# A change to a kernel

A Trainium2 kernel in raw Bass. Each change is traced through the code before it is run; then its result is given, and at the end why.

## The inputs

From the reference program:

~~~python
D_MODEL = 1024
BATCH = 1
SEQ = 512
DEPTH = 1
GRID_W = 64
N_Q_HEADS = 16
N_KV_HEADS = 4
HEAD_DIM = 64
ROPE_THETA = 10000.0
Q_BLOCK = 128
SSD_EXPAND = 2
D_INNER = SSD_EXPAND * D_MODEL
SSD_HEAD_DIM = 64
N_SSD_HEADS = D_INNER // SSD_HEAD_DIM
N_SSD_GROUPS = 4
D_STATE = 128
D_CONV = 5
CHUNK = 128
D_FF = 4 * D_MODEL
EPS = 1e-6
ATTN_Q_DIM = N_Q_HEADS * HEAD_DIM
ATTN_KV_DIM = N_KV_HEADS * HEAD_DIM
CONV_DIM = D_INNER + 2 * N_SSD_GROUPS * D_STATE
D_IN_PROJ = ATTN_Q_DIM + 2 * ATTN_KV_DIM + CONV_DIM + D_INNER + 2 * N_SSD_HEADS + 2 * D_MODEL
DEPTH_2 = 2
N_A = max(1, DEPTH_2 // 2)
N_B = DEPTH_2 - N_A
D_RNN = 1280
RNN_BLOCKS = 10
RNN_BW = D_RNN // RNN_BLOCKS
CONV_WIDTH = 4
LRU_C = 8.0
N_HEADS = 8
QK_NOPE = 128
QK_ROPE = 64
V_DIM = 128
KV_RANK = 256
Q_RANK = 384
ATTN_SCALE = (QK_NOPE + QK_ROPE) ** -0.5
_drawn_inputs = setup_inputs
def setup_inputs(seed=0):
    out = dict(first_inputs(seed))
    for name, value in second_inputs(seed + 1).items():
        if name != "x":
            out[name + "_2"] = value
    return out
def setup_inputs(seed=0):
    import zlib
    import numpy as np
    out = dict(_drawn_inputs(seed))
    spreads = {}
    factors = {'norm1_w': 8.0,
     'norm2_w': 5.822,
     'q_norm_w': 8.0,
     'k_norm_w': 8.0,
     'conv_b': 8.0,
     'ssd_D': 8.0,
     'ssd_norm_w': 8.0,
     'norm_a_2': 4.027,
     'b_rg_2': 8.0,
     'b_ig_2': 8.0,
     'norm_kv_2': 8.0,
     'kv_norm_2': 8.0,
     'norm_b_2': 8.0,
     'q_norm_2': 8.0,
     'final_norm_2': 2.839}
    for name, (base, spread) in spreads.items():
        noise = np.random.default_rng([zlib.crc32(name.encode()), seed]).standard_normal(out[name].shape)
        drawn = base * np.exp(spread * noise) if base else spread * noise
        out[name] = __import__('jax').numpy.asarray(drawn.astype(out[name].dtype))
    for name, factor in factors.items():
        out[name] = (out[name] * factor).astype(out[name].dtype)
    return out
~~~

## The kernel

This version passes the check below. Parts that the changes do not touch are left out, as marked.

~~~python
from contextlib import ExitStack
import concourse.bass as bass
from concourse import mybir
F32 = mybir.dt.float32
F32R = mybir.dt.float32r
BF16 = mybir.dt.bfloat16
ALU = mybir.AluOpType
ACT = mybir.ActivationFunctionType
AX = mybir.AxisListType.X
P = 128
D_MODEL, SEQ = 1024, 512
N_Q, N_KV, HD = 16, 4, 64
# ... lines 13 to 19 left out
KT = D_MODEL // P
FOLDED = 2 * N_SSD
NCH = SEQ // P
# ... lines 23 to 40 left out
_PRM = [("norm1", KT), ("norm2", KT), ("qn", 1), ("kn", 1), ("cw", 5 * 24), ("cb", 24), ("ssdD", PAIRS),
        ("ssdn", PAIRS), ("na", KT), ("cw2", 4 * RT), ("cb2", RT), ("brg", RT), ("big", RT), ("lam", RT),
        ("nkv", KT), ("kvn", CKT), ("nb", KT), ("qn2", CQT), ("fin", KT), ("bada", 6 * KT), ("c", KT)]
# ... lines 44 to 182 left out
NORMS = ([("n1", KT), ("ssd", PAIRS)] + [(name, 1) for name in QK] + [("n2", KT), ("na", KT), ("nkv", KT), ("ckv", CKT), ("cq", CQT), ("fin", KT)])
# ... lines 184 to 187 left out
TOKEN_NORMS = [name for name, _ in NORMS if name not in QK_AT]
ROOT_AT = {name: j for j, name in enumerate(TOKEN_NORMS)}
POOLED = {"ssd": PAIRS - 1, "n2": KT - 2, "na": KT - 1, "nkv": KT - 1, "fin": KT - 2}
# ... lines 191 to 230 left out
def build(nc, d):
    with ExitStack() as ctx:
# ... lines 233 to 248 left out
        xF = sb("x_stream", [P, KT, SEQ])
# ... lines 250 to 270 left out
        ident = r32(ident_r[:, :])
        identb, mask_kq, mask_qk = (cstb[:, i * P:(i + 1) * P] for i in range(3))
        def col(name, i=0, n=1):
            a = PCOL[name][0] + i
            return prm[:, a:a + n]
# ... lines 276 to 346 left out
        bank = [ctx.enter_context(nc.psum_tensor(f"bank{i}", [P, SEQ], F32)) for i in range(8)]
        PST = CB = bank[2]
        XT, STF, STB, YP = bank[3:7]
        M, S, OP = bank[3:5], bank[5:7], bank[7]
# ... lines 351 to 359 left out
        HALF_SUMS, HALF_ROWS = (bank[2], bank[7]), (bank[2], bank[4])
# ... lines 361 to 364 left out
        s_in, s_rates, tap_done, s_x, s_rope, s_x2, s_out = sem("inputs_in"), sem("rates_in"), sem("conv_first_tap"), [sem(f"x_in{b}") for b in range(2)], sem("rope_in"), sem("x_again"), sem("out_done")
# ... lines 366 to 370 left out
        vec_prep = sem("vector_prep")
        ada_in, ada2_in = ([sem(f"{n}{b}") for b in range(w)] for n, w in (("ada_in", KT), ("ada2_in", 2)))
        ada_acc, ada_red, mod_ready = sem("ada_added"), sem("ada_reduced"), sem("mod_ready")
        c_th, c_ready = sem("silu_c"), sem("silu_c_ready")
# ... lines 375 to 377 left out
        rows_ready, rows_kept, qk_std, qk_inv = sem("rstd_rows"), sem("rstd_rows_kept"), sem("qk_std"), sem("qk_rstd")
# ... lines 379 to 395 left out
        k_ready, q_ready, fills = sem("k_ready"), sem("q_ready"), sem("fills")
        swapped, rot_step, rope_done = sem("halves_swapped"), sem("rotation_product"), sem("roped")
        turned = sem("pair_turned")
        qk_done, exp_done, pv_done, o_ev = sem("scores"), sem("probs"), sem("pv"), sem("attn_out")
        mx_done, mx_red, rows_done, row_ready = sem("max_scores"), sem("max_taken"), sem("max_row"), sem("max_row_in_q")
        mrg = sem("merged")
        lam_e, lam_l = sem("lam_exp"), sem("lam_ln")
        c20, rg_th, ig_th, t2_done, xbi_done, s_done, xbs_done = (sem(n) for n in (
            "conv2_first", "rg_tanh", "ig_tanh", "tanh_half", "gated_x", "sqrt_done", "gated_x_scaled"))
        xb_scaled, gt_scaled = sem("xb_scaled"), sem("gt_scaled")
        p_ready, a_exp, am1_done, a_full = (sem(n) for n in ("decay_variance", "decay", "decay_minus_one", "decay_full"))
        g_th = sem("gate_tanh")
        ck_x = sem("c_normed")
        kr_ready, kn_hi, qr_ready, qn_hi, gh_th = (sem(n) for n in (
            "krope", "kn_hi", "qrope", "qn_hi", "gate2_tanh"))
        qk2, top2_taken, shift2_ready, exp2, normed2, turned2, by_key2, pv2, yb = (sem(n) for n in (
            "scores2", "max2_taken", "shift2", "probs2", "probs2_normed", "probs2_turned", "probs2_by_key", "pv2", "attn2_gated"))
        fin_ready = sem("final_ready")
        lat_scaled, gh_scaled = sem("latent_scaled"), sem("gate2_scaled")
        rope2_in = sem("rope2_in")
        def wait_tile(eng, name):
            eng.wait_ge(gemm_done, TILES[name][0] + 1)
        def wait_evac(eng, name):
            b, used = BANK_OF[name]
            eng.wait_ge(evac[b], used + 1)
        def gb(name):
            return bank[BANK_OF[name][0]]
        def inc_evac(ins, name):
            ins.then_inc(evac[BANK_OF[name][0]], 1)
        def by_token(norm):
            return roots[:, NCH * ROOT_AT[norm]:NCH * (ROOT_AT[norm] + 1)]
        def probs_of(h):
            if h % 2 == 0:
                return PT
            return PT_odd if h // 2 < NCH else qF[:, 0:NCH, :]
# ... lines 431 to 436 stand in the diff
            return by_token("fin")[:, half * NCH // 2:(half + 1) * NCH // 2]
        block = ctx.enter_context(nc.Block())
        @block.sync
        def _(sp):
            for n, dst in (("prm", prm), ("cst", cst), ("cstb", cstb)):
                sp.dma_start(dst[:, :], d[n]).then_inc(s_in, 16)
            for half in range(2):
                k = slice(half * KT // 2, (half + 1) * KT // 2)
                sp.dma_start(xF[:, k, :], d["x"][:, k, :]).then_inc(s_x[half], 16)
            for p in range(KT):
                sp.dma_start(piece[p][:, :, :], d["ada"][p].rearrange("p (k n) -> p k n", k=2)).then_inc(ada_in[p], 16)
                if p == KT // 2:
                    sp.dma_start(raw[0][:, :], d["ws"][0]).then_inc(w_in[0], 16)
            for s in range(1, RAW_RING):
                sp.dma_start(raw[s][:, :], d["ws"][s]).then_inc(w_in[s], 16)
            sp.dma_start(tbc[:, :], d["tb"].partition_broadcast(P)).then_inc(s_rates, 16)
            whole = (N_SLABS - RAW_RING + 1) // RAW_RING * RAW_RING
            with sp.Fori(RAW_RING, whole, RAW_RING) as s0:
                for b in range(RAW_RING):
                    sp.wait_ge(lo_done, s0 + (b - RAW_RING + 1))
                    sp.dma_start(raw[b][:, :], d["ws"][bass.ds(s0 + b, 1)].rearrange("o p n -> (o p) n"))\
                        .then_inc(w_in[b], 16)
            for s in range(whole, N_SLABS):
# ... lines 460 to 470 stand in the diff
            def fill_attention():
                parts = [(r32(kH[g][HD:HD + 1, :]), 1.0) for g in range(N_KV)]
                for n, (part, value) in enumerate(parts):
                    nc.gpsimd.memset(part, value).then_inc(fills, 1)
                    pool.wait_ge(fills, n + 1)
            def add_square(norm, k):
                n, step = STAT_AT[norm][0] + k, POOL_AT[norm] + k - 1
                pool.wait_ge(sq_ready, n + 1)
                if k == 1:
                    at = list(POOLED).index(norm)
                    pool.wait_ge(stat_mm, SUM_AT[list(POOLED)[at - 1] if at else "n1"])
                    first = sq[(n - 1) % 2]
                else:
                    pool.wait_ge(sq_added, step)
                    first = sq_sum
                nc.gpsimd.tensor_tensor(sq_sum[:, :], first[:, :], sq[n % 2][:, :], ALU.add).then_inc(sq_added, 1)
            squares = {}
            for i in range(1, PAIRS - 1):
                squares.setdefault(slab_of((between(i + 1) or [("so", N_GROUPS - 1, 0)])[0]) + (AHEAD + 1 if i + 1 in LATE_ROUND else 4), []).append(("ssd", i))
            for norm, kind in (("n2", "wo"), ("na", "m2"), ("nkv", "oa"), ("fin", "ob")):
                for m in range(1, POOLED[norm]):
                    tile = (kind, FQ - 1, m) if kind == "m2" else (kind, 1, m) if kind == "oa" else (kind, m)
                    squares.setdefault(min((TILES[tile][1] + TILES[tile][2] - 1) // BPS + RING, N_SLABS), []).append((norm, m))
            def rotate(name):
                j = QK_AT[name]
                pool.wait_ge(s_rope, 16)
                pool.wait_ge(swapped, j + 1)
                if j:
                    pool.wait_ge(rope_done, j)
                nc.gpsimd.tensor_tensor(t[3][:, :], t[j % 2][:, :], rope1[:, 0, :], ALU.mult).then_inc(rot_step, 1)
                nc.gpsimd.tensor_tensor(t[2][:, :], t[2][:, :], rope1[:, 1, :], ALU.mult).then_inc(rot_step, 1)
            def mask_exponents(i):
                for dd in range(2):
                    half, sign = Dm[:, 2 * dd:2 * dd + 2, :].rearrange("p r (c l) -> p (r c) l", c=NCH), 1 - 2 * dd
# ... lines 505 to 531 left out
                nc.gpsimd.tensor_tensor(halves[1][:, :, 1, :], halves[0][:, :, 1, :], r32(halves[1][:, :, 0, :]), ALU.subtract)\
                    .then_inc(lo_done, 1)
            def low(n, done):
                b = n % RING
                pool.wait_ge(hi_done, done)
                nc.gpsimd.tensor_tensor(wlo[b][:, :], raw[n % RAW_RING][:, :], r32(whi[b][:, :]), ALU.subtract)\
                    .then_inc(lo_done, 1)
            fill_at = slab_of(("so", N_GROUPS - 1, KT - 1))
            folded = range(slab_of(("dt",)), slab_of(("dt",)) + KT // BPS)
            stops = sorted({0, folded.stop, fill_at, *summed, *turns, *squares, *masked_at, N_SLABS} - {n for n in (*turns, *squares) if n > N_SLABS})
            for s, end in zip(stops, stops[1:]):
                for name in turns.get(s, ()):
                    rotate(name)
                for i in masked_at.get(s, ()):
                    mask_exponents(i)
                for norm, k in squares.get(s, ()):
                    add_square(norm, k)
                for h in summed.get(s, ()):
                    add_chunks(h)
                    if h == 5:
                        rotate(QK[-1])
                if s == fill_at:
                    pool.wait_ge(lo_done, s)
                    pool.wait_ge(rdyB, PAIRS)
                    fill_attention()
                turns_of_ring = (end - s) // POOL_TURN
                if turns_of_ring > 1:
                    with pool.Fori(s, s + turns_of_ring * POOL_TURN, POOL_TURN) as s0:
                        for j in range(POOL_TURN):
                            low(s + j, s0 + (j + 1))
                    s += turns_of_ring * POOL_TURN
                for n in range(s, end):
                    if n in folded:
                        fold_low(n)
                    else:
# ... lines 567 to 572 stand in the diff
            A = nc.scalar.activation
            state = {"hi": 0}
            def hi_upto(s):
                while state["hi"] <= min(s, N_SLABS - 1):
                    n = state["hi"]
                    act.wait_ge(w_in[n % RAW_RING], 16 * (n // RAW_RING + 1))
                    if n >= RING:
                        act.wait_ge(gemm_done, LAST_TILE.get(n - RING, 0) + 1)
                    A(whi[n % RING][:, :], raw[n % RAW_RING][:, :], ACT.Copy).then_inc(hi_done, 1)
                    state["hi"] += 1
            def tile_in(name):
                hi_upto(slab_of(name) + AHEAD)
                wait_tile(act, name)
            def square(norm, k, src, scale=1.0):
                n = STAT_AT[norm][0] + k
                if n >= 2:
                    who, steps = SQ_USED[n - 2]
                    act.wait_ge({"pe": stat_mm, "pool": sq_added, "ve": n1_added}[who], steps)
                A(sq[n % 2][:, :], src, ACT.Square, scale=scale).then_inc(sq_ready, 1)
            def root(norm, scale):
                act.wait_ge(stat_mm, SUM_AT[norm])
                A(by_token(norm), PST[:, 0:NCH], ACT.Sqrt, bias=eps, scale=scale).then_inc(std_ready, 1)
            def keep_rows(norm, out):
                act.wait_ge(rows_ready, ROOT_AT[norm] + 1)
                A(out[:, :], PST[:, :], ACT.Copy).then_inc(rows_kept, 1)
            act.wait_ge(s_in, 48)
            act.wait_ge(vec_prep, 1)
            A(cth, col("c", 0, KT), ACT.Tanh, scale=0.5).then_inc(c_th, 1)
            for k in range(KT):
                if k % (KT // 2) == 0:
                    act.wait_ge(s_x[k // (KT // 2)], 16)
                square("n1", k, xF[:, k, :])
            root("n1", 1.0 / D_MODEL)
            def keep_mod_rows(n):
                act.wait_ge(mod_sum, n + 1)
                if n == 0:
                    ins = A(scale_rows, SCALE_ROWS[:, 0:ROW_W], ACT.Copy)
                else:
                    if n == 3:
                        act.wait_ge(mod_turned, 1)
                    ins = A(shift_rows[n - 1], SHIFT_ROWS[(n - 1) % 2][:, 0:P], ACT.Copy)
                ins.then_inc(mod_kept, 1)
            keep_mod_rows(0)
            for q in range(N_PARTS):
# ... lines 617 to 620 left out
                for k in range(q * PART_KT, (q + 1) * PART_KT):
                    act.wait_ge(nfull, k + 1)
                    A(aH[:, k, :], xF[:, k, :], ACT.Identity, bias=modc[:, k:k + 1]).then_inc(hiA, 1)
# ... lines 624 to 633 left out
            def gate_early(name):
                tile_in(name)
                inc_evac(A(ga_early[:, name[1], :], gb(name)[:, :], ACT.Tanh, scale=0.5), name)
            def z_act(i):
# ... lines 638 to 640 left out
                A(zth[i % 2], gb(("z", i))[:, :], ACT.Tanh, scale=0.5).then_inc(z_th, 1)
            wait_tile(act, ("dt",))
            inc_evac(A(dtF, gb(("dt",))[:, :], ACT.Copy), ("dt",))
# ... lines 644 to 652 left out
            def first_tap(name):
# ... lines 654 to 657 left out
                A(t[q % 2][:, :], gb(name)[:, :], ACT.Identity, scale=cwh[:, 2 * 24 + i:2 * 24 + i + 1],
# ... lines 659 to 664 left out
            A(csF, YP[0:R2, :], ACT.Copy).then_inc(cs_sb, 1)
# ... lines 666 to 681 left out
            def gated_high(i):
                act.wait_ge(yz_ready, i + 1)
                A(bH[:, i % KT, :], t_yz[i % 2], ACT.Copy, scale=w05[:, i:i + 1]).then_inc(hiB, 1)
                square("ssd", i, t_yz[i % 2], 0.5)
            for i in range(PAIRS):
                g = i // PPG
                if i % PPG == 0:
                    act.wait_ge(bt_done, g + 1)
                    A(BT[:, :, :], STB[:, :], ACT.Copy).then_inc(bt_ev, 1)
# ... lines 691 to 706 left out
                A(XS[2][:, :, :], XT[:, :], ACT.Copy).then_inc(x_kept, 1)
# ... lines 708 to 732 left out
            def qk_copy(name):
# ... lines 734 to 738 left out
                inc_evac(A(t[j % 2][:, :], gb(name)[:, :], ACT.Copy, scale=col(name[0] + "n")), name)
# ... lines 740 to 748 left out
            def max_row(h):
                act.wait_ge(rows_done, h + 1)
                A(qL[h % Q_RING][HD:HD + 1, :], ROW[0:1, :], ACT.Copy, scale=-1.0).then_inc(row_ready, 1)
            for n, name in enumerate(QK):
# ... lines 753 to 765 left out
                if n == KVT:
                    for c in range(NCH):
# ... lines 768 to 770 left out
                        inc_evac(A(vv[:, c, :, :], gb(("v", c))[:, 0:N_KV * HD].rearrange("p (g d) -> p g d", g=N_KV),
                                   ACT.Copy), ("v", c))
            def round_pair(u):
                act.wait_ge(o_ev, u + 1)
                A(bH[:, u, :], OQ[u % 2][:, :], ACT.Copy).then_inc(hiB, 1)
            def spread_inverse(u):
# ... lines 777 to 781 left out
                A(t[4 + u % 2][:, :].rearrange("p (i d) -> p i d", d=HD),
                  inv_sum[:, :, None].broadcast_to([P, 2 * NCH, HD]), ACT.Copy).then_inc(inverse_spread, 1)
            def keep_inverse(u):
                act.wait_ge(inverse_turned, SCANNED + u + 1)
                A(t[4 + u % 2][:, :], SUMS[:, :], ACT.Copy).then_inc(inverse_kept, 1)
            def query_high(h):
# ... lines 788 to 793 left out
                for rows in (own, other):
                    A(qHH[b][rows, :], qF[own, u, :], ACT.Copy).then_inc(q_high, 1)
            qk_root(QK[-1])
            for h in range(N_Q):
                u = h // 2
                for c in range(NCH):
# ... lines 800 to 804 left out
                    A(probs_of(h)[:, c, :], S[n % 2][:, :], ACT.Exp, scale=HD ** -0.5).then_inc(exp_done, 1)
# ... lines 806 to 841 left out
            def keep_sums(j):
                act.wait_ge(mod_sum, 1 + N_PARTS + j)
                A(sums_row[:, :], ADA[:, :], ACT.Copy).then_inc(mod_kept, 1)
# ... lines 845 to 848 left out
            for m in range(KT):
                if m >= 2:
                    act.wait_ge(mrg, m - 1)
                if m >= N_EARLY:
                    tile_in(("ga", m))
                    inc_evac(A(t[m % 2][:, :], gb(("ga", m))[:, :], ACT.Tanh, scale=0.5), ("ga", m))
                tile_in(("gs", m))
                inc_evac(A(t[2 + m % 2][:, :], gb(("gs", m))[:, :], ACT.Tanh, scale=0.5), ("gs", m))
# ... lines 857 to 861 left out
                A(cH[:, m, :], t[4 + m % 2][:, :], ACT.Copy, scale=0.5).then_inc(hiC, 1)
# ... lines 863 to 865 left out
            act.dma_start(xF[:, :, :], d["x"]).then_inc(s_x2, 16)
            for m in range(KT):
# ... lines 868 to 871 left out
                square("n2", m, xF[:, m, :])
# ... lines 873 to 878 left out
            for f in range(FQ):
# ... lines 880 to 887 left out
                for m in range(KT):
                    hi_upto(slab_of(("m2", f, m)) + AHEAD)
                    if f == FQ - 1:
                        wait_evac(act, ("m2", f, m))
                        A(aH[:, m, :], xF[:, m, :], ACT.Copy, scale=col("na", m)).then_inc(hiA, 1)
                        square("na", m, xF[:, m, :])
# ... lines 894 to 896 left out
            def conv_first(n):
# ... lines 898 to 901 left out
                A(xacc[n % XB][:, :], gb(("xb", n))[:, :], ACT.Identity, scale=col("cw2", 3 * RT + n),
                  bias=col("cb2", n)).then_inc(c20, 1)
            def conv_hi(n):
# ... lines 905 to 907 left out
                A(xH[n % XB][:, :], xacc[n % XB][:, :], ACT.Copy).then_inc(hiX, 1)
            def gates(n):
# ... lines 910 to 914 left out
                inc_evac(A(t[2][:, :], gb(("rg", n))[:, :], ACT.Tanh, scale=0.5, bias=hbr[:, n:n + 1]), ("rg", n))
# ... lines 916 to 918 left out
                inc_evac(A(t[4 + n % 2][:, :], gb(("ig", n))[:, :], ACT.Tanh, scale=0.5,
                           bias=hbr[:, RT + n:RT + n + 1]), ("ig", n))
                wait_evac(act, ("rg", n))
                A(t2[:, n, :], t[2][:, :], ACT.Tanh, scale=nsp[:, n:n + 1], bias=nsp[:, n:n + 1]).then_inc(t2_done, 1)
                if n:
                    act.wait_ge(am1_done, n)
                A(t[3][:, :], t[2][:, :], ACT.Exp, scale=nsp2[:, n:n + 1], bias=nsp2[:, n:n + 1]).then_inc(a_exp, 1)
            def roots(first, count):
                for n in range(first, first + count):
# ... lines 928 to 934 left out
                    A(root_v[n % 2][:, :], t[n % 2][:, :], ACT.Sqrt, scale=-0.25).then_inc(s_done, 1)
                for n in range(first, first + count):
                    A(t2[:, n, :], t2[:, n, :], ACT.Identity, bias=ones[:, 0:1]).then_inc(a_full, 1)
            def gate_tanh(n):
# ... lines 939 to 942 left out
                A(sil[n % 2][:, :], gb(("gt", n))[:, :], ACT.Tanh, scale=0.5).then_inc(g_th, 1)
            def gate_hi(n):
                wait_evac(act, ("gt", n))
                dst, ev = (bH[:, n, :], hiB) if n < KT else (yH[n - KT][:, :], hiY)
                A(dst, yF[:, :], ACT.Copy, scale=0.5).then_inc(ev, 1)
# ... lines 948 to 970 left out
            for m in range(KT):
                hi_upto(slab_of(("oa", 1, m)) + AHEAD)
                wait_evac(act, ("oa", 1, m))
                A(aH[:, m, :], xF[:, m, :], ACT.Copy, scale=col("nkv", m)).then_inc(hiA, 1)
                square("nkv", m, xF[:, m, :])
# ... lines 976 to 980 left out
            for k in range(KT):
# ... lines 982 to 985 left out
                A(bH[:, k, :], xF[:, k, :], ACT.Copy, scale=col("nb", k)).then_inc(hiB, 1)
            def latent(norm, kind, tiles, n0):
                for i in range(tiles):
# ... lines 989 to 993 left out
                    inc_evac(A(ckf[:, i, :], gb((kind, i))[:, :], ACT.Copy), (kind, i))
# ... lines 995 to 998 left out
            for i in range(CKT):
                act.wait_ge(ck_x, i + 1)
                A(ckH[:, i, :], t[i % 2][:, :], ACT.Copy).then_inc(hiK, 1)
# ... lines 1002 to 1004 left out
            def gate_tanh2(h):
# ... lines 1006 to 1009 left out
                A(G[h % 3][:, :], gb(("gh", h))[:, :], ACT.Tanh, scale=0.5).then_inc(gh_th, 1)
            def values_in(g):
                for c in range(NCH):
                    name = ("vh", g, c)
                    tile_in(name)
                    inc_evac(A(vm[:, c, :, :], gb(name)[:, :], ACT.Copy), name)
            def key_hi(h):
                tile_in(("kn", h))
                A(knH[h % 2][:, :], gb(("kn", h))[:, :], ACT.Copy).then_inc(kn_hi, 1)
            def query_hi(h):
                tile_in(("qn", h))
                A(qnH[h % 2][:, :], gb(("qn", h))[:, :], ACT.Copy).then_inc(qn_hi, 1)
            def exponentials(h):
                b = h % 2
                for n, c in enumerate(BY_SIZE, NCH * h):
                    keys = (c + 1) * P
                    act.wait_ge(shift2_ready, n + 1)
                    A(S2[c][:, 0:keys], S2[c][:, 0:keys], ACT.Exp, bias=shift2[b][:, c:c + 1], scale=SCALE2,
                      accum_out=sum2[b][:, c:c + 1]).then_inc(exp2, 1)
            def keep_by_key(h):
                for j in range(NCH):
                    act.wait_ge(turned2, NCH * h + j + 1)
                    A(PT2[:, j, j * P:SEQ], S2[j][:, j * P:SEQ], ACT.Copy).then_inc(by_key2, 1)
            def round_head(h):
                act.wait_ge(yb, h + 1)
                A(aH[:, h, :], t[2][:, :], ACT.Copy, scale=0.5).then_inc(hiA, 1)
            for i in range(CQT):
                act.wait_ge(ck_x, CKT + i + 1)
                A(cqH[:, i, :], t[i % 2][:, :], ACT.Copy).then_inc(hiK, 1)
# ... lines 1039 to 1043 left out
            act.wait_ge(tap_done, FIRST_ROPE + 1)
            for rows in (slice(0, QK_ROPE), slice(QK_ROPE, P)):
                A(qrHH[0][rows, :], t[0][0:QK_ROPE, :], ACT.Copy).then_inc(tap_done, 1)
            gate_tanh2(1)
            for h in range(N_HEADS):
                if h:
                    round_head(h - 1)
                exponentials(h)
                if h + 1 < N_HEADS:
                    hi_upto(slab_of(("qn", h + 1)) + AHEAD)
                    key_hi(h + 1)
                    query_hi(h + 1)
                else:
                    hi_upto(slab_of(("ob", 0)) + AHEAD)
                keep_by_key(h)
                if h + 2 < N_HEADS:
                    gate_tanh2(h + 2)
                if (h + 1) % VHEADS == 0 and h + 1 < N_HEADS:
                    values_in((h + 1) // VHEADS)
            round_head(N_HEADS - 1)
            A(small[:, 81:82], eps, ACT.Sqrt)
            for m in range(KT - 2):
                hi_upto(slab_of(("ob", m)) + AHEAD)
                wait_evac(act, ("ob", m))
                square("fin", m, xF[:, m, :])
            hi_upto(N_SLABS - 1)
            for half in range(2):
                w = token_half(half)
                for m in (KT - 2, KT - 1):
                    b, used = BANK_OF[("ob", m)]
                    act.wait_ge(evac[b], used + 1 + half)
                    n = STAT_AT["fin"][0] + m
                    if half == 0:
                        act.wait_ge(sq_added, SQ_USED[n - 2][1])
                    A(sq[n % 2][:, w], xF[:, m, w], ACT.Square).then_inc(sq_ready, 1)
# ... lines 1079 to 1084 stand in the diff
            def start(name):
                b, used = BANK_OF[name]
                if used:
                    pe.wait_ge(evac[b], used)
                elif b == 2:
                    pe.wait_ge(ck_x, CKT + CQT)
            def weights(name):
                _, at, blocks = TILES[name]
                for n in range(at, at + blocks):
                    if n == at or n % BPS == 0:
                        pe.wait_ge(lo_done, n // BPS + 1)
                    yield n // BPS % RING, (n % BPS) * P
            def split_mm(out, lh, ll, rh, rl, first, last):
                mm(out, lh, rh, start=first, stop=False)
                mm(out, lh, rl, start=False, stop=False)
                return mm(out, ll, rh, start=False, stop=last)
            def rounded_of(made):
                for low, high in ((rdyA, hiA), (rdyB, hiB), (rdyC, hiC), (rdyK, hiK), (rdyX, hiX), (rdyY, hiY)):
                    if made is low:
                        return high
            def feature_tile(name, hi, lo, ready=None, mid=None, late=None):
                start(name)
                blocks = TILES[name][2]
                for k, (b, o) in enumerate(weights(name)):
                    if ready:
                        made, n = ready(k) if callable(ready) else (ready[0], ready[1] + k + 1)
                        pe.wait_ge(rounded_of(made), n)
                        mm(gb(name)[:, :], whi[b][:, o:o + P], hi(k), start=(k == 0), stop=False)
                        mm(gb(name)[:, :], wlo[b][:, o:o + P], hi(k), start=False, stop=False)
                        pe.wait_ge(made, n)
                        ins = mm(gb(name)[:, :], whi[b][:, o:o + P], lo(k), start=False, stop=(k == blocks - 1))
                    else:
                        ins = split_mm(gb(name)[:, :], whi[b][:, o:o + P], wlo[b][:, o:o + P], hi(k), lo(k), k == 0,
                                       k == blocks - 1)
# ... lines 1119 to 1174 left out
            def rows(norm):
                pe.wait_ge(rstd_ready, ROOT_AT[norm] + 1)
                r = by_token(norm)
                for c in range(NCH):
                    ins = nc.tensor.transpose(PST[:, c * P:(c + 1) * P], r[:, c:c + 1].broadcast_to([P, P]), ident)
                ins.then_inc(rows_ready, 1)
# ... lines 1181 to 1191 left out
            def turn_sums(j):
                pe.wait_ge(mod_kept, 1 + N_PARTS + j)
                for b in range(NCH):
                    ins = nc.tensor.transpose(ADA[:, b * P:(b + 1) * P], sums_row[:, b * P:(b + 1) * P], ident)
                ins.then_inc(ada_red, 1)
            def scale_piece(p):
                pe.wait_ge(ada_in[p], 16)
                for kk in range(2):
                    k = 2 * p + kk
                    for j in range(ROW_GROUPS):
                        r = slice(j * P // ROW_GROUPS, (j + 1) * P // ROW_GROUPS)
                        ins = mm(SCALE_ROWS[r, 0:ROW_W], csl[:, k:k + 1].broadcast_to([P, P // ROW_GROUPS]),
# ... lines 1204 to 1206 left out
            def shift_part(q):
# ... lines 1208 to 1212 left out
                for k in range(KT):
                    for j in range(PART_KT):
                        r = slice(j * P // PART_KT, (j + 1) * P // PART_KT)
                        ins = mm(SHIFT_ROWS[q % 2][r, 0:P], csl[:, k:k + 1].broadcast_to([P, P // PART_KT]),
                                 part[:, k, j * P:(j + 1) * P], start=(k == 0), stop=(k == KT - 1))
                ins.then_inc(mod_sum, 1)
            def turn_scale():
                pe.wait_ge(mod_kept, 1)
                for b in range(ROW_W // P):
                    ins = nc.tensor.transpose(SCALE_TURNED[:, b * P:(b + 1) * P], scale_rows[:, b * P:(b + 1) * P], ident)
                ins.then_inc(mod_turned, 1)
            def turn_shift(q):
# ... lines 1225 to 1227 left out
                nc.tensor.transpose(shift_turned[q], shift_rows[q], ident).then_inc(mod_turned, 1)
# ... lines 1229 to 1268 left out
            pe.wait_ge(vec_prep, 2)
# ... lines 1270 to 1295 left out
            for i in range(PAIRS):
# ... lines 1297 to 1301 left out
                for c in range(NCH):
                    ins = nc.tensor.transpose(XT[:, c * P:(c + 1) * P], xsF[i % 2][:, c * P:(c + 1) * P], ident)
                ins.then_inc(xt_done, 1)
                if pg == 0:
# ... lines 1306 to 1309 left out
                    for c in range(NCH):
                        ins = nc.tensor.transpose(STB[:, c * P:(c + 1) * P], BF[g % 2][:, c * P:(c + 1) * P], ident)
# ... lines 1312 to 1410 left out
            def turn_inverse(u):
                pe.wait_ge(inverse_spread, SCANNED + u + 1)
                for i in range(NCH):
                    ins = nc.tensor.transpose(SUMS[:, i * P:(i + 1) * P], t[4 + u % 2][:, i * P:(i + 1) * P], ident)
# ... lines 1415 to 1578 left out
            def turn_probs(h):
                pe.wait_ge(normed2, NCH * (h + 1))
                for j in range(NCH):
                    for c in range(j, NCH):
                        w = slice(c * P, (c + 1) * P)
                        ins = nc.tensor.transpose(S2[j][:, w], PQ[:, c, j * P:(j + 1) * P], ident)
# ... lines 1585 to 1620 left out
                    output_blocks((0, 1), KT - 2, KT - 1)
                    output_blocks((2,), 1, 2)
                values2(h)
                if (h + 1) % VHEADS == 0 and h + 1 < N_HEADS:
                    values_tiles((h + 1) // VHEADS)
            output_blocks((2,), 2, KT - 1)
            output_blocks((0, 1), KT - 1, KT)
            output_blocks((2,), KT - 1, KT)
            for m in range(3, KT - 2):
                feature_tile(("ob", m), in_a, in_a_lo)
            wait_evac(pe, ("ob", 0))
            def half_tile(name, half, mid):
                w, blocks = token_half(half), TILES[name][2]
                for k, (b, o) in enumerate(weights(name)):
                    ins = split_mm(gb(name)[:, w], whi[b][:, o:o + P], wlo[b][:, o:o + P], in_a(k)[:, w], in_a_lo(k)[:, w],
                                   k == 0, k == blocks - 1)
                    if k == blocks // 2 - 1:
                        mid()
                ins.then_inc(gemm_done, 1)
            def half_sums(src, half, first, last):
                for c in range(NCH // 2):
                    t0 = half * SEQ // 2 + c * P
                    ins = mm(HALF_SUMS[half][:, c:c + 1], src[:, t0:t0 + P], ones[:, 0:1], start=(first and c == 0),
                             stop=(last and c == NCH // 2 - 1))
                return ins
            def half_stat(half, m):
                n0 = STAT_AT["fin"][0]
                if m == KT - 2:
                    pe.wait_ge(sq_added, POOL_AT["fin"] + KT - 3)
                    half_sums(sq_sum, half, True, False)
                pe.wait_ge(sq_ready, n0 + m + 1 + 2 * half)
                half_sums(sq[(n0 + m) % 2], half, False, m == KT - 1).then_inc(stat_mm, 1)
            def half_rows(half):
                pe.wait_ge(rstd_ready, ROOT_AT["fin"] + 1 + half)
                r = roots_of_half(half)
# ... lines 1656 to 1661 stand in the diff
            half_tile(("ob", KT - 1), 0, lambda: half_stat(0, KT - 2))
            half_tile(("ob", KT - 2), 1, lambda: half_stat(0, KT - 1))
            half_rows(0)
            half_tile(("ob", KT - 1), 1, lambda: half_stat(1, KT - 2))
            half_stat(1, KT - 1)
            half_rows(1)
        @block.vector
        def _(ve):
            v = Steps(ve, v_step)
            V = nc.vector
            ve.wait_ge(s_in, 48)
            v(V.tensor_copy(ident_r[:, :], cst[:, 0:P]))
            v(V.memset(eps, EPS))
            v(V.tensor_scalar(cwh, prm[:, PCOL["cw"][0]:PCOL["cw"][0] + 6 * 24], 0.5, None, ALU.mult))
            v(V.tensor_scalar(w05, col("ssdn", 0, PAIRS), 0.5, None, ALU.mult))
            V.tensor_scalar(hbr, prm[:, PCOL["brg"][0]:PCOL["brg"][0] + 2 * RT], 0.5, None, ALU.mult).then_inc(vec_prep, 1)
            v.settle()
            V.tensor_tensor(fold, ident[:, 0:FOLDED], ident[:, FOLDED:P], ALU.add).then_inc(vec_prep, 1)
            V.scalar_tensor_tensor(lt[:, 0:RT], col("lam", 0, RT), -1.0, col("lam", 0, RT), ALU.mult, ALU.min)\
                .then_inc(lam_e, 1)
            ve.wait_ge(c_th, 1)
            v(V.tensor_scalar(csl, cth, 0.5, 0.5, ALU.mult, ALU.add))
            v.settle()
            V.tensor_tensor(csl, csl, col("c", 0, KT), ALU.mult).then_inc(c_ready, 1)
            ve.wait_ge(c_ready, 1)
            def ada_add(p, into):
                k = p % KT
                src = piece2[p % 2]
                ve.wait_ge(ada2_in[p % 2], 16 * ((p - KT) // 2 + 1))
                if k == 0:
                    V.tensor_scalar(into[:, :], src[:, :], csl[:, 0:1], None, ALU.mult).then_inc(ada_acc, 1)
                else:
                    ve.wait_ge(ada_acc, p - KT)
                    V.scalar_tensor_tensor(into[:, :], src[:, :], csl[:, k:k + 1], into[:, :], ALU.mult,
                                           ALU.add).then_inc(ada_acc, 1)
            def ada_finish(j):
# ... lines 1698 to 1700 left out
                V.tensor_tensor(modc[:, w].rearrange("p (g b) -> p g b", g=SUM_GROUPS), sums,
                                col("bada", 2 * KT * j, 2 * KT).rearrange("p (g b) -> p g b", g=SUM_GROUPS), ALU.add)\
                    .then_inc(mod_ready, 1)
                ve.wait_ge(mod_ready, j)
            def inverse(norm):
                ve.wait_ge(std_ready, ROOT_AT[norm] + 1)
                V.reciprocal(by_token(norm), by_token(norm)).then_inc(rstd_ready, 1)
            def wait_rows(norm):
                ve.wait_ge(rows_ready, ROOT_AT[norm] + 1)
            def norm_split(n0, gain, hi, lo, hi_sem, hi0, rdy, shift=None):
# ... lines 1711 to 1718 left out
                for k in range(KT):
# ... lines 1720 to 1722 left out
                    V.scalar_tensor_tensor(t[k % 2][:, :], xF[:, k, :], gain(k), PST[:, :], ALU.mult, ALU.mult)\
# ... lines 1724 to 1727 left out
            def gain_low(norm, k, lo, hi, hi_sem, hi0, rdy):
                ve.wait_ge(hi_sem, hi0 + k + 1)
                V.scalar_tensor_tensor(lo(k) if lo is bL else lo[:, k, :], xF[:, k, :], col(norm, k), r32(hi[:, k, :]), ALU.mult, ALU.subtract)\
# ... lines 1731 to 1738 left out
            def scale_finish():
                ve.wait_ge(mod_turned, 1)
                turned_rows = SCALE_TURNED[:, 0:ROW_W].rearrange("p (b j r) -> p j b r", j=ROW_GROUPS, r=P // ROW_GROUPS)[:, :, :, 0]
                V.tensor_tensor(modc[:, KT:2 * KT].rearrange("p (j b) -> p j b", j=ROW_GROUPS), turned_rows,
                                col("bada", KT, KT).rearrange("p (j b) -> p j b", j=ROW_GROUPS), ALU.add).then_inc(mod1_ready, 1)
                ve.wait_ge(mod1_ready, 1)
            def shift_finish(q):
# ... lines 1746 to 1748 left out
                V.tensor_tensor(modc[:, w], turned_rows, col("bada", q * PART_KT, PART_KT), ALU.add).then_inc(mod1_ready, 1)
                ve.wait_ge(mod1_ready, q + 2)
            def scale_rows_of_x(k):
                V.scalar_tensor_tensor(xF[:, k, :], xF[:, k, :], gain1[:, k:k + 1], PST[:, :], ALU.mult, ALU.mult)\
                    .then_inc(nfull, 1)
            def low_a(k):
                ve.wait_ge(nfull, k + 1)
                ve.wait_ge(hiA, k + 1)
                V.scalar_tensor_tensor(aL[:, k, :], xF[:, k, :], modc[:, k:k + 1], r32(aH[:, k, :]), ALU.add, ALU.subtract)\
                    .then_inc(rdyA, 1)
            scale_finish()
            v(V.scalar_tensor_tensor(gain1, modc[:, KT:2 * KT], 1.0, col("norm1", 0, KT), ALU.add, ALU.mult))
# ... lines 1761 to 1828 left out
            bias = tbc[:, None, 0:R2].broadcast_to([P, NCH, R2])
# ... lines 1830 to 1858 left out
            for c in halves:
                v.settle(0 if c.start else 1)
                V.scalar_tensor_tensor(aT[:, c, :], x_arg[:, c, :], -1.0, tbc[:, None, R2:2 * R2].broadcast_to([P, NCH // 2, R2]),
# ... lines 1862 to 1882 left out
            def so_evac(name):
                _, g, m = name
                wait_tile(ve, name)
                if g == 0:
                    inc_evac(V.tensor_copy(xF[:, m, :], gb(name)[:, :]), name)
                else:
                    inc_evac(V.tensor_tensor(xF[:, m, :], xF[:, m, :], gb(name)[:, :], ALU.add), name)
# ... lines 1890 to 1894 left out
            for i in range(PAIRS):
# ... lines 1896 to 1900 left out
                for n, (buf, tab, dd) in enumerate(((XS[0], wS, 0), (XS[1], wS, 1))):
                    h0 = dd * N_SSD + 2 * i
                    ins = V.tensor_tensor(buf[:, :, :].rearrange("p c (h d) -> p c h d", h=2), xt,
                                          tab[:, :, h0:h0 + 2, None].broadcast_to([P, NCH, 2, HD]), ALU.mult)
# ... lines 1905 to 1908 left out
                V.tensor_tensor(Ex[:, :, :], Ex[:, :, :], CF[g % 2][:, None, :].broadcast_to([P, 4, SEQ]), ALU.mult)\
# ... lines 1910 to 1938 left out
                V.tensor_tensor(Dm[:, 0:2, :], Dm[:, 0:2, :], CB[:, None, :].broadcast_to([P, 2, SEQ]), ALU.mult)\
# ... lines 1940 to 1957 left out
                v(V.scalar_tensor_tensor(YP[:, :], yz, col("ssdD", i), YP[:, :], ALU.mult, ALU.add))
# ... lines 1959 to 2082 left out
            for m in range(KT):
                out = t[4 + m % 2]
                wait_evac(ve, ("gs", m))
                v(V.scalar_tensor_tensor(xF[:, m, :], t[2 + m % 2][:, :], 1.0, xF[:, m, :], ALU.add, ALU.mult))
                v.settle()
                ve.wait_ge(rows_kept, 1)
                v(V.tensor_tensor(xF[:, m, :], xF[:, m, :], rs_ssd[:, :], ALU.mult))
# ... lines 2090 to 2098 left out
                V.tensor_tensor(out[:, :], out[:, :], xF[:, m, :], ALU.add).then_inc(mrg, 1)
# ... lines 2100 to 2108 left out
            for m in range(KT):
                name = ("wo", m)
                wait_tile(ve, name)
                inc_evac(V.scalar_tensor_tensor(xF[:, m, :], gb(name)[:, :], modc[:, 2 * KT + m:2 * KT + m + 1],
                                                xF[:, m, :], ALU.mult, ALU.add), name)
                if m == KT // 2:
                    ada_finish(2)
                    v(V.scalar_tensor_tensor(gain2, modc[:, 4 * KT:5 * KT], 1.0, col("norm2", 0, KT), ALU.add, ALU.mult))
# ... lines 2117 to 2121 left out
            def recurrence_rates():
# ... lines 2123 to 2125 left out
                v(V.scalar_tensor_tensor(e, col("lam", 0, RT), 0.0, lp, ALU.min, ALU.subtract))
# ... lines 2127 to 2129 left out
            for f in range(FQ):
# ... lines 2131 to 2140 left out
                for m in range(KT):
                    name = ("m2", f, m)
                    wait_tile(ve, name)
                    inc_evac(V.scalar_tensor_tensor(xF[:, m, :], gb(name)[:, :], modc[:, 5 * KT + m:5 * KT + m + 1],
                                                    xF[:, m, :], ALU.mult, ALU.add), name)
# ... lines 2146 to 2164 left out
            def conv_taps2(n):
                name, out = ("xb", n), xacc[n % XB]
                ve.wait_ge(c20, n + 1)
                for j in range(3):
                    sh = 3 - j
                    ins = V.scalar_tensor_tensor(out[:, sh:SEQ], gb(name)[:, 0:SEQ - sh], col("cw2", j * RT + n),
# ... lines 2171 to 2243 left out
            def add_to_stream(name, m):
                wait_tile(ve, name)
                inc_evac(V.tensor_tensor(xF[:, m, :], xF[:, m, :], gb(name)[:, :], ALU.add), name)
# ... lines 2247 to 2262 left out
            def compress(norm, gain, n0, tiles, lo):
# ... lines 2264 to 2269 left out
                for i in range(tiles):
# ... lines 2271 to 2273 left out
                    V.scalar_tensor_tensor(t[i % 2][:, :], ckf[:, i, :], col(gain, i), PST[:, :], ALU.mult, ALU.mult)\
# ... lines 2275 to 2389 left out
                shift_of(h, NCH - 1)
                if h:
                    split_head(h - 1)
                norm_probs(h)
                if h + 1 < N_HEADS:
                    key_low(h + 1)
                    query_rope(h + 1)
                    query_low(h + 1)
                if h + 2 < N_HEADS:
                    scale_tile(("gh", h + 2), rstd_kv, gh_scaled)
                    gate2(h + 2)
            gated_out(N_HEADS - 1)
            split_head(N_HEADS - 1)
            for m in range(KT - 2):
                add_to_stream(("ob", m), m)
            def add_half(m, half):
                name, w = ("ob", m), token_half(half)
                ve.wait_ge(gemm_done, TILES[name][0] + 1 + 2 * half)
                inc_evac(V.tensor_tensor(xF[:, m, w], xF[:, m, w], gb(name)[:, w], ALU.add), name)
            def inverse_of_half(half):
                ve.wait_ge(std_ready, ROOT_AT["fin"] + 1 + half)
                V.reciprocal(roots_of_half(half), roots_of_half(half)).then_inc(rstd_ready, 1)
            def scale_half(m, half):
                w = token_half(half)
                V.scalar_tensor_tensor(xF[:, m, w], xF[:, m, w], col("fin", m), HALF_ROWS[half][:, 0:SEQ // 2], ALU.mult,
                                       ALU.mult).then_inc(fin_ready, 1)
            add_half(KT - 2, 0)
            add_half(KT - 1, 0)
            inverse_of_half(0)
            add_half(KT - 2, 1)
            ve.wait_ge(rows_ready, ROOT_AT["fin"] + 1)
            for m in range(KT - 1):
                scale_half(m, 0)
            add_half(KT - 1, 1)
# ... lines 2424 to 2430 stand in the diff
           b_rg_2, w_ig_2, b_ig_2, lru_lambda_2, w_out_a_2, norm_kv_2, w_dkv_2, kv_norm_2, w_uk_2, w_uv_2, norm_b_2,
           w_in_b_2, q_norm_2, w_uq_2, w_out_b_2, final_norm_2):
    import ml_dtypes
    import numpy as np
    import concourse.bacc as bacc
    from concourse.bass_utils import run_bass_kernel_spmd
    f32 = np.float32
    def arr(a):
        return np.asarray(a, f32)
    w_in, w_in_b, w_in_a = arr(w_in)[0], arr(w_in_b_2)[0], arr(w_in_a_2)[0]
    w_so, w_wa, w_wo = arr(w_ssd_out)[0], arr(w_attn_out)[0], arr(w_o)[0]
    w_m1, w_m2, w_oa, w_ob = arr(w_mlp1)[0], arr(w_mlp2)[0], arr(w_out_a_2)[0], arr(w_out_b_2)[0]
    w_rg, w_ig, w_dkv = arr(w_rg_2)[0], arr(w_ig_2)[0], arr(w_dkv_2)
    w_uk, w_uv, w_uq = arr(w_uk_2), arr(w_uv_2), arr(w_uq_2)[0]
    HR = QK_ROPE // 2
    o_k = N_Q * HD
    o_v = o_k + N_KV * HD
    o_xs = o_v + N_KV * HD
    o_B = o_xs + D_INNER
    o_C = o_B + N_GROUPS * D_STATE
    o_z = o_C + N_GROUPS * D_STATE
    o_dt = o_z + D_INNER
    o_ga = o_dt + 2 * N_SSD
    o_gs = o_ga + D_MODEL
    def cols(w, a, i=0, n=P):
        return w[:, a + n * i:a + n * (i + 1)]
    turn_order = np.arange(QK_ROPE).reshape(2, 2, HR // 2).transpose(1, 0, 2).ravel()
    def matrix(name):
        kind, i = name[0], name[1] if len(name) > 1 else 0
        return {
            "dt": lambda: np.tile(cols(w_in, o_dt, 0, 2 * N_SSD), (1, P // FOLDED)), "B": lambda: cols(w_in, o_B, i),
            "C": lambda: cols(w_in, o_C, i), "xs": lambda: cols(w_in, o_xs, i), "z": lambda: cols(w_in, o_z, i),
            "so": lambda: cols(w_so[PPG * P * i:PPG * P * (i + 1)], 0, name[2]),
            "k": lambda: cols(w_in, o_k, i), "v": lambda: cols(w_in, o_v, 0, N_KV * HD), "q": lambda: cols(w_in, 0, i),
# ... lines 2465 to 2483 left out
    vectors = {
# ... lines 2485 to 2489 left out
        "qn2": feat(q_norm_2), "fin": feat(final_norm_2), "bada": feat(b_ada), "c": feat(c)}
# ... lines 2491 to 2498 left out
    half = HD // 2
# ... lines 2500 to 2527 left out
~~~

## The check

Each version is built for the chip and then run in the instruction-level simulator with its race detector on. The run must end, and the outputs must be finite and agree with the reference within bounds. A version can fail by a data race, a semaphore race, a deadlock, NaN or inf, wrong values, a read of memory that it has not written, or a refusal by the build. The simulator fills memory that was never written with NaN and refuses most reads of bytes that still belong to an earlier tile. The race detector takes semaphore waits and drains, with what follows from them, as order. Queue order serves between TensorE's matmuls and transposes, except in the row-tile case below; on another engine it does not order a compute instruction's write after an earlier compute instruction's read, whatever the distance. It also counts as data races, when nothing orders them, two engines on one PSUM bank and 32-partition quadrant, reads included; two matmuls from different row tiles of one tiling mode into one bank and quadrant; and two Pool instructions in which different Q7 cores both read or both write the same 16 partitions, the cores being counted from each operand's start partition. A wait on an engine's compute instruction covers its earlier compute instructions. Most reads of SBUF or PSUM bytes last written under another tensor's name are refused, padding included.

## Change 1, to the kernel above

~~~diff
--- before.py
+++ after.py
@@ -431,6 +431,8 @@
         chunks_added, sums_taken, sums_inverted, inverse_turned = exp_masked, st_done, rec_done, xt_done
         inverse_kept, q_high, inverse_spread = x_kept, e_ready, xs_sc
         ADDED_AT, SCANNED = 2 * PAIRS, PAIRS
+        last_rows_kept, last_scaled, LAST_ROWS, SCALED_BASE = c_th, vec_prep, 2, 2
+        last_rows, POOL_SCALED = t[0][:, 0:SEQ // 2], 2
         def token_half(half):
             return slice(half * SEQ // 2, (half + 1) * SEQ // 2)
         def roots_of_half(half):
@@ -460,11 +462,19 @@
                 sp.wait_ge(lo_done, s - RAW_RING + 1)
                 sp.dma_start(raw[s % RAW_RING][:, :], d["ws"][s]).then_inc(w_in[s % RAW_RING], 16)
             out = d["out"].rearrange("k p n -> p k n")
-            for half, step in ((0, 2), (1, 1)):
-                w = token_half(half)
-                for m in range(0, KT, step):
-                    sp.wait_ge(fin_ready, half * KT + m + step)
-                    sp.dma_start(out[:, m:m + step, w], xF[:, m:m + step, w]).then_inc(s_out, 16)
+            w = token_half(0)
+            for m in range(0, KT, 2):
+                sp.wait_ge(fin_ready, m + 2)
+                sp.dma_start(out[:, m:m + 2, w], xF[:, m:m + 2, w]).then_inc(s_out, 16)
+            w = token_half(1)
+            for i in range(KT - POOL_SCALED):
+                m = POOL_SCALED + i
+                sp.wait_ge(fin_ready, KT + i + 1)
+                sp.dma_start(out[:, m:m + 1, w], xF[:, m:m + 1, w]).then_inc(s_out, 16)
+                if i % 3 == 2:
+                    m = i // 3
+                    sp.wait_ge(last_scaled, SCALED_BASE + m + 1)
+                    sp.dma_start(out[:, m:m + 1, w], xF[:, m:m + 1, w]).then_inc(s_out, 16)
             sp.wait_ge(s_out, 16 * (KT + KT // 2))
         @block.gpsimd
         def _(pool):
@@ -567,6 +577,10 @@
                         low(n, n + 1)
             for norm, k in squares.get(N_SLABS, ()):
                 add_square(norm, k)
+            pool.wait_ge(last_rows_kept, LAST_ROWS)
+            for m in range(POOL_SCALED):
+                nc.gpsimd.tensor_tensor(xF[:, m, token_half(1)], xF[:, m, token_half(1)], last_rows, ALU.mult)\
+                    .then_inc(last_scaled, 1)
         @block.scalar
         def _(act):
             a = Steps(act, a_step)
@@ -1079,6 +1093,11 @@
                 act.wait_ge(stat_mm, SUM_AT["fin"] + 2 * half)
                 A(roots_of_half(half), HALF_SUMS[half][:, 0:NCH // 2], ACT.Sqrt, bias=eps, scale=1.0 / D_MODEL)\
                     .then_inc(std_ready, 1)
+                if half == 0:
+                    for m in range(POOL_SCALED):
+                        A(xF[:, m, token_half(1)], xF[:, m, token_half(1)], ACT.Copy, scale=col("fin", m))
+            act.wait_ge(rows_ready, ROOT_AT["fin"] + 3)
+            A(last_rows, HALF_ROWS[0][:, 0:SEQ // 2], ACT.Copy).then_inc(last_rows_kept, 1)
         @block.tensor
         def _(pe):
             mm = nc.tensor.matmul
@@ -1656,6 +1675,10 @@
                 for c in range(NCH // 2):
                     ins = nc.tensor.transpose(HALF_ROWS[half][:, c * P:(c + 1) * P], r[:, c:c + 1].broadcast_to([P, P]), ident)
                 ins.then_inc(rows_ready, 1)
+                if half:
+                    for c in range(NCH // 2):
+                        ins = nc.tensor.transpose(HALF_ROWS[0][:, c * P:(c + 1) * P], r[:, c:c + 1].broadcast_to([P, P]), ident)
+                    ins.then_inc(rows_ready, 1)
             for m in (KT - 2, KT - 1):
                 start(("ob", m))
             half_tile(("ob", KT - 2), 0, lambda: None)
@@ -2424,7 +2447,7 @@
             scale_half(KT - 1, 0)
             inverse_of_half(1)
             ve.wait_ge(rows_ready, ROOT_AT["fin"] + 2)
-            for m in range(KT):
+            for m in range(POOL_SCALED, KT):
                 scale_half(m, 1)
 def kernel(x, c, w_ada, b_ada, norm1_w, norm2_w, w_in, q_norm_w, k_norm_w, conv_w, conv_b, A_log, dt_bias, ssd_D,
            ssd_norm_w, w_attn_out, w_ssd_out, w_o, w_mlp1, w_mlp2, norm_a_2, w_in_a_2, conv_w_2, conv_b_2, w_rg_2,
~~~

### Trace

1. The diff, hunk by hunk.
 - Names: `last_rows_kept` is `c_th` (threshold 2), `last_scaled` is `vec_prep` (base 2), and `last_rows` is `t[0][:, 0:256]`.
 - Sync engine: the output DMAs of half 1 are reordered to rows 2..7, with rows 0 and 1 interleaved on `last_scaled`.
 - Pool: after its last `add_square`, it waits `c_th` >= 2 and does two in-place multiplies on `xF[:, 0..1, 256:512]`.
 - ScalarE: two in-place gain copies on the same bytes after the half-0 root, then a wait on `rows_ready` and a copy of bank 2 into `t[0]`.
 - TensorE: in `half_rows(1)`, two extra transposes into `HALF_ROWS[0]` (bank 2) with a third `rows_ready` increment.
 - VectorE: `scale_half(m, 1)` now runs for m = 2..7 only.

2. `c_th` counts. The printed increment is the tanh at the start, value 1, and VectorE waits `c_th` >= 1 before `csl`. The new increment is also ScalarE's and lifts it to 2. Could VectorE's early wait be met by the new one? ScalarE reaches it only after `rows_ready`, which needs VectorE's final reciprocal, far past the early wait. Pool's wait for 2 can be met only by both increments. Closed on the printed lines; some semaphore lines are left out.

3. `vec_prep` counts. VectorE increments at `hbr` (1) and `fold` (2). ScalarE waits for 1, TensorE for 2. Pool adds 3 and 4. Can Pool's increments meet the older waits? Pool waits for `c_th` 2, which follows ScalarE's own old wait in its stream and, through `rows_ready`, TensorE's old wait. VectorE's increments are also earlier, since `rstd_ready` for half 1 follows them on VectorE. The sync engine waits 3 for m = 0 and 4 for m = 1, so each wait needs the matching Pool multiply; both multiplies come from one queue, with operands starting at partition 0, hence the same core split. No ambiguity remains.

4. `rows_ready` counts. With R = `ROOT_AT["fin"]`, the earlier norms give R, half 0 gives R+1, the first part of half 1 gives R+2, and the extra pair gives R+3. VectorE waits R+1 and R+2 as before; ScalarE waits R+3. TensorE is the only producer.

5. Bank 2, first hazard: VectorE reads `HALF_ROWS[0]` in `scale_half(m, 0)` while the new transposes overwrite it. Is the last read, `scale_half(KT - 1, 0)`, ordered before? VectorE runs it, then `inverse_of_half(1)`, which increments `rstd_ready`. TensorE's `half_rows(1)` waits `rstd_ready` >= R+2. A wait on that reciprocal covers the earlier VectorE reads, so bank 2 is free. `HALF_SUMS[0]`, also bank 2, was read by ScalarE's half-0 root, whose `std_ready` led to the first reciprocal. Its accumulation group is closed.

6. Bank collisions after that. TensorE writes bank 4, increments to R+2, then writes bank 2 while VectorE reads bank 4. The PSUM page of the Trainium skill reports clean runs on different banks. ScalarE reads bank 2 only after R+3, and no later TensorE or VectorE access to bank 2 is printed. The half-1 sums are in bank 7. The transposes cover columns 0..255 and the copy reads `0:SEQ // 2`, exactly those, so nothing stale is read.

7. ScalarE gain copies: `A(xF[:, m, token_half(1)], ..., ACT.Copy, scale=col("fin", m))` for m = 0, 1. The bytes were written by VectorE's `add_to_stream(("ob", m), m)`, and ScalarE passed `wait_evac` for those tiles before squaring. Another hazard: ScalarE's own `square("fin", m, ...)` reads these bytes, and queue order does not order a write after a read. The copies come after `act.wait_ge(stat_mm, SUM_AT["fin"] + 2 * half)`. TensorE reached that increment after `sq_ready` for the half-0 squares of KT-2 and KT-1, which are later ScalarE instructions and cover squares 0 and 1. The order is therefore semaphored. A `[P,1]` scale on Copy is used elsewhere, as in `scale=w05[:, i:i + 1]`, and the ScalarE page allows a per-partition pointer scale.

8. Does anyone need the unscaled bytes later? `scale_half(m, 1)` skips m = 0, 1; `add_half` touches only KT-2 and KT-1; the statistic takes rows 0 and 1 from `sq_sum` made earlier. VectorE's `scale_half(0, 0)` writes columns 0..255, and the half-0 DMAs read those same columns, disjoint from 256..511.

9. `t[0]` as scratch. Earlier users include VectorE temporaries and ScalarE reads such as `qrHH[0]` from `t[0][0:QK_ROPE, :]`. Are they ordered before ScalarE writes it? R+3 follows TensorE's wait on VectorE's last reciprocal, covering VectorE's earlier use, and `half_stat(1, KT - 1)` waits for the last ScalarE square, covering ScalarE's earlier reads. Pool's earlier work is covered too: TensorE waited `sq_added` at its final value. The only printed later user is Pool. Pool reads under the name `t[0]`, the name it was written under, at the same 256 columns. The allocation of `t` is left out, but its uses take [P, SEQ] views.

10. Pool multiplies. They need the gain copies and `last_rows`; both are ScalarE instructions at or before the `c_th` increment, so the wait covers them. Operands are all SBUF [128, 256], so the PSUM ban on GpSimd is respected: this is why bank 2 is copied first. The math is x * gain * row, the same product as `scale_half`; TensorE's extra transposes use `roots_of_half(1)`, the right half.

11. Output DMAs. Half 0 waits 2, 4, 6, 8. Half 1: VectorE increments `fin_ready` at m = 2..7 to 9..14; i = 0 waits 9 and ships row 2, i = 3 waits 12 and ships row 5, i = 5 waits 14 and ships row 7. At i = 2 row 0 ships and at i = 5 row 1 ships. The count is 4 + 6 + 2 = 12 transfers, 192, equal to `16 * (KT + KT // 2)`. All rows are covered once.

12. Cycle check. Pool blocks on ScalarE, ScalarE on TensorE's last transposes, TensorE on VectorE's reciprocal, VectorE on ScalarE's half-1 root. That root needs TensorE's half-1 sums, which need of Pool's work only what is done before Pool's new wait, such as `add_square`. No engine waits for the sync engine here. The chain ends.

13. Forecast: no fault was found. The riskiest new access is the second use of bank 2, closed by `pe.wait_ge(rstd_ready, ROOT_AT["fin"] + 1 + half)` behind `scale_half(KT - 1, 0)`; next is the in-place gain copy, closed by the `stat_mm` wait. The remaining doubt is an unseen alias of `c_th` or `vec_prep`. The version is expected to pass.

Verdict before the run: it passes the check (chance of passing: 88 in 100).

### Result

The version passed the check. It also gave the right result on a Trainium2 chip.

## Why change 1 passed

A near version failed with a data race:

~~~text
PsumBankConflict: PSUM bank conflict (core 0): Activation READ(bank4) and the earlier DVE READ(bank4) both use PSUM bank 4, partitions 0-31, and nothing orders them: the earlier instruction is DVE instruction #1347 and engine Activation is only synchronized with DVE instructions through #1341.
[cut]
~~~

From that version to this one:

~~~diff
--- before.py
+++ after.py
@@ -1097,6 +1097,6 @@
                     for m in range(POOL_SCALED):
                         A(xF[:, m, token_half(1)], xF[:, m, token_half(1)], ACT.Copy, scale=col("fin", m))
-            act.wait_ge(rows_ready, ROOT_AT["fin"] + 2)
-            A(last_rows, HALF_ROWS[1][:, 0:SEQ // 2], ACT.Copy).then_inc(last_rows_kept, 1)
+            act.wait_ge(rows_ready, ROOT_AT["fin"] + 3)
+            A(last_rows, HALF_ROWS[0][:, 0:SEQ // 2], ACT.Copy).then_inc(last_rows_kept, 1)
         @block.tensor
         def _(pe):
@@ -1676,4 +1676,8 @@
                     ins = nc.tensor.transpose(HALF_ROWS[half][:, c * P:(c + 1) * P], r[:, c:c + 1].broadcast_to([P, P]), ident)
                 ins.then_inc(rows_ready, 1)
+                if half:
+                    for c in range(NCH // 2):
+                        ins = nc.tensor.transpose(HALF_ROWS[0][:, c * P:(c + 1) * P], r[:, c:c + 1].broadcast_to([P, P]), ident)
+                    ins.then_inc(rows_ready, 1)
             for m in (KT - 2, KT - 1):
                 start(("ob", m))
~~~

The easiest place to break is the tail, where two engines need the same half-1 norm rows at once: VectorE in `scale_half(m, 1)` for m = 2..7, ScalarE to fill `last_rows` for Pool, which cannot read PSUM.

The near version copied `HALF_ROWS[1][:, 0:SEQ // 2]`, which is bank 4, after `ROOT_AT["fin"] + 2`. VectorE starts reading bank 4 on that same count, so nothing ordered the two reads. The message names this: Activation READ(bank4) against DVE READ(bank4), with Activation synchronized only through an earlier DVE instruction. The rule is that two engines on one bank and quadrant conflict, reads included; the check's text and message give it, and the Trainium skill's PSUM page reports the error on silicon for ScalarE and VectorE reads.

Here TensorE transposes the rows a second time into `HALF_ROWS[0]`, bank 2, and ScalarE waits for `ROOT_AT["fin"] + 3`. VectorE's last bank 2 read, `scale_half(KT - 1, 0)`, precedes `inverse_of_half(1)`, whose increment `half_rows(1)` awaits with `pe.wait_ge(rstd_ready, ROOT_AT["fin"] + 1 + half)`. So bank 2 is free of VectorE before TensorE writes it, and TensorE is done with it before ScalarE reads.

The trace in hindsight. The forecast was right. Steps 5 and 6 decided it: VectorE's reads of bank 2 end before the transposes, and ScalarE then reads bank 2 while VectorE reads bank 4. Recounted: `rows_ready` goes to R+1, R+2, R+3; the half-1 waits on `fin_ready` run 9 to 14; 4 + 6 + 2 = 12 transfers give 192. Steps 2 and 3 rested partly on left-out lines for other uses of `c_th` and `vec_prep`, and step 9 on the unprinted allocation of `t`. The pass settles for the checker the doubt about those aliases; the chip run shows a right result there.

To carry over. When a change makes a second engine read PSUM rows that another engine is already reading, check that the two reads are in different banks or ordered by a semaphore, since two reads collide as well; if the rows are copied to another bank, check that bank's last reader is waited for.
